# A change to a kernel

A Trainium2 kernel in Tile. Each change is traced through the code before it is run; then its result is given, and at the end why.

## The inputs

From the reference program:

~~~python
D_MODEL = 1024
BATCH = 1
SEQ = 256
DEPTH = 2
D_MIX = D_MODEL
HEAD_DIM = 64
N_FOX_HEADS = 4
N_GMLP_GROUPS = 4
N_NSA_HEADS = 4
N_NSA_KV = 1
N_POOL_GROUPS = 4
W_FOX = N_FOX_HEADS * HEAD_DIM
W_GMLP = N_GMLP_GROUPS * HEAD_DIM
W_NSA = N_NSA_HEADS * HEAD_DIM
W_POOL = N_POOL_GROUPS * HEAD_DIM
W_NSA_KV = N_NSA_KV * HEAD_DIM
IN_SPLITS = (W_FOX, W_FOX, W_FOX, N_FOX_HEADS, W_GMLP, W_GMLP, W_NSA, W_NSA_KV, W_NSA_KV, W_NSA_KV, W_NSA_KV, W_NSA_KV, W_NSA_KV, 3 * N_NSA_HEADS, W_POOL)
N_IN = 3 * W_FOX + N_FOX_HEADS + 2 * W_GMLP + W_NSA + 6 * W_NSA_KV + 3 * N_NSA_HEADS + W_POOL
D_FF = 2816
ROPE_THETA = 500000.0
ROPE_DIM = HEAD_DIM // 4
Q_BLOCK = 128
NSA_Q_BLOCK = 64
GMLP_CHUNK = 128
CMP_LEN = 32
CMP_STRIDE = 16
CMP_HIDDEN = 256
SEL_LEN = 64
SEL_TOP = 16
WINDOW = 512
POOL_SIZES = (2, 4, 8, 16)
FFN_RES_WEIGHT = 0.5
EPS = 1e-6
NEG_INF = -1e30
SEL_FORCE = 1e3
kernel_name = 'hybrid_fox_gmlp_nsa_pool_macaron'
F32 = jnp.float32
~~~

The reference program's inputs, by name, type and shape:

~~~text
x: float32 [1, 256, 1024]
ffn1_norm: float32 [2, 1024]
ffn1_w1: float32 [2, 1024, 2816]
ffn1_w3: float32 [2, 1024, 2816]
ffn1_w2: float32 [2, 2816, 1024]
mix_norm: float32 [2, 1024]
w_in: float32 [2, 1024, 2192]
w_out: float32 [2, 1024, 1024]
fox_f_bias: float32 [2, 4]
fox_q_norm: float32 [2, 64]
fox_k_norm: float32 [2, 64]
gmlp_v_norm: float32 [2, 256]
gmlp_w_s: float32 [2, 4, 128, 128]
gmlp_b_s: float32 [2, 4, 128]
nsa_q_norm: float32 [2, 64]
nsa_kc_norm: float32 [2, 64]
nsa_ks_norm: float32 [2, 64]
nsa_kw_norm: float32 [2, 64]
nsa_cmp_pos_k: float32 [2, 32, 64]
nsa_cmp_k_w1: float32 [2, 2048, 256]
nsa_cmp_k_w2: float32 [2, 256, 64]
nsa_cmp_pos_v: float32 [2, 32, 64]
nsa_cmp_v_w1: float32 [2, 2048, 256]
nsa_cmp_v_w2: float32 [2, 256, 64]
nsa_gate_bias: float32 [2, 12]
pool_w: float32 [2, 4, 64, 64]
pool_scale: float32 [2, 256]
ffn2_norm: float32 [2, 1024]
ffn2_w1: float32 [2, 1024, 2816]
ffn2_w3: float32 [2, 1024, 2816]
ffn2_w2: float32 [2, 2816, 1024]
~~~

## The kernel

This version passes the check below. Parts that the changes do not touch are left out, as marked.

~~~python
from types import SimpleNamespace
import numpy as np
import concourse.bass as bass
import concourse.tile as tile
from concourse import mybir
from concourse._compat import with_exitstack
F32 = mybir.dt.float32
F32R = mybir.dt.float32r
AF = mybir.ActivationFunctionType
ALU = mybir.AluOpType
AX = mybir.AxisListType
PSUM = bass.MemoryType.PSUM
L = 2
T = 256
D = 1024
DFF = 2816
NM = DFF // 128
EPS = 1e-6
NEG = -1e30
NC = 15
NTILES = 35
_COLS = {}
_o = 0
for _n, _w in (("fq", 256), ("fk", 256), ("fv", 256), ("ff", 4), ("gu", 256), ("gv", 256), ("nq", 256),
               ("kc", 64), ("vc", 64), ("ks", 64), ("vs", 64), ("kw", 64), ("vw", 64), ("ng", 12), ("pz", 256)):
    _COLS[_n] = (_o, _w)
    _o += _w
NIN = _o
_GROUPS = {"A": ("kc", "vc", "gv"), "B": ("nq", "ks", "kw"), "D": ("fv", "vs", "vw", "ff", "ng"), "C": ("fq", "fk")}
_GW = {g: sum(_COLS[n][1] for n in ns) for g, ns in _GROUPS.items()}
_KORD = (2, 3, 6, 7, 4, 5, 0, 1)
def _offsets(items):
    at, o = {}, 0
    for n, w in items:
        at[n] = (o, w)
        o += w
    return at, o
_PAR, _NPAR = _offsets((("mix_g", 8), ("ffn2_g", 8), ("fgq", 1), ("fgk", 1), ("ngain", 384),
                        ("gvn", 256), ("bs", 256), ("bias16", 16), ("pos", 32), ("pscale", 2), ("kcn", 64),
                        ("cw2", 256), ("wsT", 512), ("pw", 256)))
_CON, _NCON = _offsets((("mask", 256),
                        ("rope", 64), ("crope", 32), ("cmask", 32), ("crow", 2), ("eighth", 14),
                        ("band", 1088), ("stack", 16)))
@with_exitstack
def tile_macaron(ctx, tc, xT, g0, const0, consts, params, w13, w2, wA, wB, wD, wC, wE, wcmp, wo, out):
    nc = tc.nc
    def pool(name, bufs, **kw):
        return ctx.enter_context(tc.tile_pool(name=name, bufs=bufs, **kw))
# ... lines 49 to 52 left out
    at = pool("at", 6)
    w1p = pool("w1p", 1)
    tiles = pool("tiles", NTILES)
    banks = pool("banks", 8, space=PSUM)
    def bank_a():
        a = banks.tile([128, 512], F32, name="a", tag="bank")
        return a
    def bank_h():
        h = banks.tile([128, 512], F32, name="h", tag="bank")
        return h
    def s2():
        s = tiles.tile([128, 512], F32, name="s", tag="tile")
        return s
    def halves(s):
        return s.rearrange("p (a n) -> p a n", a=2)
    def split(src, n, cuts=2, loads=1):
        h = spl.tile([128, 2048], F32R)
        lo = spl.tile([128, 2048], F32R)
        r = raws.tile([128, 2048], F32)
        def part(a, b):
            nc.sync.dma_start(r[:, a:b], src[:, a:b])
            for i in range(a, b, n // cuts):
                c = slice(i, min(i + n // cuts, b))
                nc.scalar.activation(h[:, c], r[:, c], AF.Copy)
                nc.vector.tensor_tensor(lo[:, c], r[:, c], h[:, c].bitcast(F32), op=ALU.subtract)
        for i in range(loads):
            part(n * i // loads, n * (i + 1) // loads)
        return (h[:, :n], lo[:, :n]) if loads else (h[:, :n], lo[:, :n], part)
    def split_scaled(src, scale, n=T):
        hl = tiles.tile([128, 2 * n], F32R, name="hl", tag="tile")
        th, tl = hl[:, :n], hl[:, n:]
        if scale is None:
            nc.scalar.activation(th, src, AF.Copy)
            nc.vector.tensor_tensor(tl, src, th.bitcast(F32), op=ALU.subtract)
        else:
            nc.scalar.activation(th, src, AF.Copy, scale=scale)
            nc.vector.scalar_tensor_tensor(tl, src, scale, th.bitcast(F32), op0=ALU.mult, op1=ALU.subtract)
        return th, tl, hl
    def mm3(o, wgt, mov, start, stop):
        nc.tensor.matmul(o, wgt[0], mov[0], start=start, stop=False)
        nc.tensor.matmul(o, wgt[0], mov[1], start=False, stop=False)
        return nc.tensor.matmul(o, wgt[1], mov[0], start=False, stop=stop)
    def mm2(o, wgt, mov, start, stop):
        nc.tensor.matmul(o, wgt[0], mov[2], start=start, stop=False)
        return nc.tensor.matmul(o[:, :T], wgt[1], mov[0], start=False, stop=stop)
    g0t = const.tile([128, 8 * L], F32)
    x = const.tile([128, 8, T], F32)
# ... lines 100 to 105 left out
    for _ in range(5):
        nc.tensor.matmul(hot[:, :256], idle[:, :128], idle, start=True, stop=True)
    c0t = const.tile([128, 384], F32)
    cst = const.tile([128, _NCON], F32)
    ident, tri1 = c0t[:, 0:128], c0t[:, 128:384]
    tri, ones = tri1[:, 0:128], tri1[:, 128:256]
    def C(name, p=128):
        o, w = _CON[name]
        return cst[0:p, o:o + w]
    mhalf = const.tile([128, 16], F32)
    nc.vector.memset(mhalf, -0.5)
    mask = C("mask")
    kcz = const.tile([128, 2, 16], F32)
    vbd = const.tile([128, 2, 128], F32)
    pcm = const.tile([128, 8, 32], F32)
# ... lines 121 to 123 left out
    def inv_rms(ss, n, width, p=128):
        ms = wk.tile([128, 16], F32)
        nc.gpsimd.tensor_scalar(ms[:p, :width], ss, 1.0 / n, EPS, op0=ALU.mult, op1=ALU.add)
        iv = wk.tile([128, 16], F32)
        nc.gpsimd.tensor_tensor(iv[:p, :width], ms[:p, :width], mhalf[:p, :width], op=ALU.pow)
        return iv[:p, :width]
    class Norm:
        def __init__(self, gain):
            self.gain, self.xs, self.sq = gain, [], []
        def chunk(self, k):
            self.operand(k)
            self.square(k)
        def operand(self, k):
            self.xs.append(split_scaled(x[:, k, :], self.gain[:, k:k + 1]))
        def square(self, k):
            if k % 2:
                j = s2()
                nc.scalar.activation(j, x[:, k - 1:k + 1, :].rearrange("p a n -> p (a n)"), AF.Square)
                self.sq.append(j)
            if k % 4 == 3:
                b, a = self.sq.pop(), self.sq.pop()
                nc.gpsimd.tensor_tensor(a, a, b, op=ALU.add)
                self.sq.append(a)
        def total(self):
            a, b = self.sq
            nc.gpsimd.tensor_tensor(a, a, b, op=ALU.add)
            nc.gpsimd.tensor_tensor(a[:, 0:T], a[:, 0:T], a[:, T:2 * T], op=ALU.add)
            self.sq = [a]
        def rstd(self):
            a, = self.sq
            p = bank_h()
            for t in range(2):
                nc.tensor.matmul(p[:, t:t + 1], a[:, 128 * t:128 * t + 128], ones[:, 0:1], start=True, stop=True)
            ms = wk.tile([128, 2], F32)
            nc.vector.tensor_scalar(ms, p[:, 0:2], 1.0 / D, EPS, op0=ALU.mult, op1=ALU.add)
            rs = wk.tile([128, 2], F32)
            nc.gpsimd.tensor_tensor(rs, ms, mhalf[:, 0:2], op=ALU.pow)
            return rs
    def finish(k, accs, factor, norm):
        for acc in accs:
            nc.vector.scalar_tensor_tensor(x[:, k, :], acc, factor, x[:, k, :], op0=ALU.mult, op1=ALU.add)
        if norm is not None:
            norm.chunk(k)
        else:
            nc.sync.dma_start(out[:, k, :], x[:, k, :])
    def bcast_rows(rstd):
        p = bank_h()
        for t in range(2):
            nc.tensor.transpose(p[:, 128 * t:128 * t + 128], rstd[:, t:t + 1].to_broadcast([128, 128]), ident)
        rb = wk.tile([128, T], F32)
        nc.vector.tensor_copy(rb, p[:, :T])
        return rb
    def ffn(l, f, norm, gain, at_step):
# ... lines 177 to 179 left out
        w13s, hid, w2s, st = {}, {}, {}, {}
        def up_products(m, k):
            h, lo = w13s[m]
            for j in range(2):
                c = slice(256 * k + 128 * j, 256 * k + 128 * j + 128)
                ins = mm2(st[m][j], (h[:, c], lo[:, c]), norm.xs[k], k == 0, k == 7)
            return ins
# ... lines 187 to 211 left out
        def up(m, mid={}):
            w13s[m] = split(w13[l, f, m], 2048, cuts=4 if m < 3 else 2, loads=2 if first and m == 2 else 1)
            for fn in at_step.get(m, ()):
                fn()
            st[m] = [bank_h(), bank_h()]
            for k in range(8):
                ins = up_products(m, k)
                if k in mid:
                    with tc.issue_after(ins.ins):
                        mid[k]()
        def act(m):
            hr = halves(s2())
            for j in range(2):
                nc.scalar.activation(hr[:, j, :], st[m][j][:, T:], AF.Copy)
                nc.vector.tensor_tensor(hr[:, j, :], st[m][j][:, :T], hr[:, j, :], op=ALU.add)
            nc.vector.tensor_tensor(hr, hr, st["rb"].unsqueeze(1).to_broadcast([128, 2, T]), op=ALU.mult)
            gt = hr[:, 0, :]
            nc.scalar.activation(gt, gt, AF.Silu)
            nc.vector.tensor_tensor(gt, gt, hr[:, 1, :], op=ALU.mult)
            hid[m] = split_scaled(gt, None)
        def w2_slot(i):
            w2s[i] = split(w2[l, f, i], 2048, cuts=2)
        def down(c):
            acc = bank_a()
            for m in range(NM):
                i, o = divmod(NM * c + m, 16)
                if i not in w2s:
                    w2_slot(i)
                s = slice(128 * o, 128 * o + 128)
                mm2(acc, (w2s[i][0][:, s], w2s[i][1][:, s]), hid[m], m == 0, m == NM - 1)
            return halves(acc)
        def sums():
            st["rstd"] = norm.rstd()
        def rows():
            st["rb"] = bcast_rows(st["rstd"])
            act(0)
            act(1)
        for m in range(NM):
            if not (first and m < 2):
                up(m, ({5: sums, 7: rows} if first else {3: rows}) if m == 2 else {})
            elif m == 0:
                up_first()
            if m == 1 and not first:
                norm.total()
                sums()
            if m > 1:
                act(m)
        nxt = None if gain is None else Norm(gain)
        for c in range(8):
            acc = down(c)
            finish(c, (acc[:, 0, :], acc[:, 1, :]), 0.5, nxt)
        return nxt
    def mixer(l, norm, par):
        def Pm(name, p=128):
            o, w = _PAR[name]
            return par[0:p, o:o + w]
        xs = norm.xs
        oT = {}
        e = SimpleNamespace()
        def scales():
            norm.total()
            e.rstd = norm.rstd()
            rs8 = wk.tile([128, 2, 14], F32)
            for t in range(2):
                nc.gpsimd.tensor_scalar(rs8[:, t, :], C("eighth"), e.rstd[:, t:t + 1], None, op0=ALU.mult)
            e.rs8 = rs8
        def project(wg, n, ps):
            for q in range(2):
                h, lo = split(wg[q], 4 * n)
                for kk in range(4):
                    k = 4 * q + kk
                    s = slice(n * kk, n * kk + n)
                    for t in range(2):
                        tok = slice(128 * t, 128 * t + 128)
                        mm3(ps[t][:, :n], (xs[k][0][:, tok], xs[k][1][:, tok]), (h[:, s], lo[:, s]), k == 0, k == 7)
                    yield
        def projected(wg, n):
            ps = [bank_a(), bank_a()]
            for _ in project(wg, n, ps):
                pass
            return ps
        def head_scales(ps, nh, width, col):
            hs = wk.tile([128, 2, 8], F32)
            for t in range(2):
                sq = s2()
                nc.scalar.activation(sq[:, :width], ps[t][:, :width], AF.Square, scale=e.rstd[:, t:t + 1])
                nc.vector.tensor_reduce(hs[:, t, :nh], sq[:, :width].rearrange("p (h d) -> p h d", d=64),
                                        op=ALU.add, axis=AX.X)
            hi = wk.tile([128, 2, 8], F32)
            nc.gpsimd.tensor_scalar(hi[:, :, :nh], hs[:, :, :nh], 1.0 / 64, EPS, op0=ALU.mult, op1=ALU.add)
            hr = wk.tile([128, 2, 8], F32, name="hrt")
            nc.gpsimd.tensor_tensor(hr[:, :, :nh], hi[:, :, :nh],
                                    mhalf.rearrange("p (a b) -> p a b", a=2)[:, :, :nh], op=ALU.pow)
            ht = wk.tile([128, 2, 8], F32)
            nc.gpsimd.tensor_tensor(ht[:, :, :nh], hr[:, :, :nh], e.rs8[:, :, col:col + nh], op=ALU.mult)
            return ht
        def head_norm(ps, ht, nh, width):
            nt = [s2(), s2()]
            for t in range(2):
                nc.vector.tensor_tensor(nt[t][:, :width].rearrange("p (h d) -> p h d", d=64),
                                        ps[t][:, :width].rearrange("p (h d) -> p h d", d=64),
                                        ht[:, t, :nh].unsqueeze(2).to_broadcast([128, nh, 64]), op=ALU.mult)
            return nt
        def transposed(blocks):
            p = bank_h()
            for i, b in enumerate(blocks):
                nc.tensor.transpose(p[:, 128 * i:128 * i + 128], b, ident)
            return halves(p)
        def a_proj():
            e.pA = projected(wA[l], 384)
        def a_evac():
            kcv = halves(s2())
            gv = halves(s2())
            for t in range(2):
                nc.scalar.activation(kcv[:, t, 0:128], e.pA[t][:, 0:128], AF.Copy, scale=e.rstd[:, t:t + 1])
                nc.vector.tensor_scalar(kcv[:, t, 128:192], e.pA[t][:, 0:64], e.rstd[:, t:t + 1], None, op0=ALU.mult)
                nc.scalar.activation(gv[:, t, :], e.pA[t][:, 128:384], AF.Gelu_apprx_tanh, scale=e.rstd[:, t:t + 1])
            e.kcv, e.gv = kcv, gv
        def cmp_windows():
            pk = transposed([e.kcv[:, t, 64 * a:64 * a + 128] for a in range(2) for t in range(2)])
            pos = Pm("pos").rearrange("p (a s) -> p a s", a=2)
            e.blk, e.hid = [], {}
            for a in range(2):
                blk = s2()
                nc.gpsimd.memset(blk, 0.0)
                blk = blk.rearrange("p (s n) -> p s n", s=16)
                for par2 in range(2):
                    rows = slice(64 * par2, 64 * par2 + 64)
                    src = pk[rows, a ^ par2, :].rearrange("p (n l) -> p l n", l=16)[:, par2::2, :]
                    for half in range(2):
                        pp = slice(8 * half, 8 * half + 8)
                        nc.vector.tensor_tensor(blk[rows, pp, 0:NC], src[:, :, half:half + NC],
                                                pos[rows, a, pp].unsqueeze(2).to_broadcast([64, 8, NC]), op=ALU.add)
                e.blk.append(blk)
        def cmp_hidden(a, q):
            if q == 0:
                e.hid[a] = bank_h()
            p = e.hid[a]
            r = raws.tile([128, 2048], F32)
            nc.sync.dma_start(r, wcmp[l, a, q])
            for s in range(8):
                i = s % 4
                nc.tensor.matmul(p[32 * i:32 * i + 32, 0:256], e.blk[a][:, 8 * q + s, :], r[:, 256 * s:256 * s + 256],
                                 start=q == 0 and s < 4, stop=q == 1 and s >= 4)
            if q == 1:
                hid = s2()[:, 0:256]
                nc.vector.tensor_copy(hid, p[:, 0:256])
                e.hid[a] = hid
        def cmp_gelu(a):
            hid = e.hid[a]
            p = bank_h().rearrange("p (h n) -> p h n", h=2)
            for hb in range(2):
                nc.tensor.matmul(p[:, hb, 0:NC], hid[:, 128 * hb:128 * hb + 128], C("stack")[:, 0:NC],
                                 start=True, stop=True)
            if a == 0:
                ch = w1p.tile([128, 2, 16], F32)
                nc.scalar.activation(ch[:, :, 0:NC], p[:, :, 0:NC], AF.Gelu_apprx_tanh)
                e.ch = ch
            else:
                chv = w1p.tile([128, 2, 4, 32], F32)
                nc.gpsimd.memset(chv, 0.0)
                for hb in range(2):
                    e.gelu = nc.scalar.activation(chv[:, hb, :, 0:NC], p[:, hb, 0:NC].unsqueeze(1).to_broadcast([128, 4, NC]),
                                         AF.Gelu_apprx_tanh)
                e.chv = chv
        def cmp_out():
            cw2 = Pm("cw2").rearrange("p (a h d) -> p a h d", a=2, h=2)
            pv = bank_h()
            for hb in range(2):
                nc.tensor.matmul(pv[:, 0:64], e.chv[:, hb].rearrange("p g n -> p (g n)"), cw2[:, 1, hb, :],
                                 start=hb == 0, stop=hb == 1)
            for g in range(4):
                rows = slice(32 * g, 32 * g + 32)
                nc.vector.tensor_copy(vbd[rows, g // 2, 64 * (g % 2):64 * (g % 2) + 64], pv[rows, 0:64])
            pkc = bank_h()
            for hb in range(2):
                nc.tensor.matmul(pkc[0:NC, 0:64], e.ch[:, hb, 0:NC], cw2[:, 0, hb, :], start=hb == 0, stop=hb == 1)
            kss = wk.tile([128, 1], F32)
            kcn = w1p.tile([16, 128], F32)
            nc.scalar.activation(kcn[0:NC, 64:128], pkc[0:NC, 0:64], AF.Square, accum_out=kss[0:NC, :])
            kiv = inv_rms(kss[0:NC, :], 64, 1, NC)
            nc.vector.scalar_tensor_tensor(kcn[0:NC, 0:64], pkc[0:NC, 0:64], kiv, Pm("kcn", NC), op0=ALU.mult,
                                           op1=ALU.mult)
            cr = C("crope", NC).rearrange("p (a c) -> p a c", a=2)
            ct = w1p.tile([16, 32], F32)
            nc.vector.tensor_tensor(ct[0:NC, 0:16], kcn[0:NC, 0:16], cr[:, 0, :], op=ALU.mult)
            nc.vector.tensor_tensor(ct[0:NC, 16:24], kcn[0:NC, 8:16], cr[:, 1, 0:8], op=ALU.mult)
            nc.vector.tensor_tensor(ct[0:NC, 24:32], kcn[0:NC, 0:8], cr[:, 1, 8:16], op=ALU.mult)
            nc.vector.tensor_tensor(kcn[0:NC, 0:16], ct[0:NC, 0:16], ct[0:NC, 16:32], op=ALU.add)
            nc.vector.tensor_copy(kcn[0:NC, 64:128], kcn[0:NC, 0:64])
            e.kcn = kcn
        def cmp_keys():
            p = bank_h()
            nc.tensor.transpose(p[:, 0:NC], e.kcn[0:NC, :], ident[0:NC, 0:NC])
            for par2 in range(2):
                rows = slice(64 * par2, 64 * par2 + 64)
                nc.vector.tensor_copy(kcz[rows, par2, 0:NC], p[rows, 0:NC])
        def u_proj():
            h, lo = split(wE[l, 0], 2048)
            pu = halves(bank_h())
            for c in range(2):
                for k in range(8):
                    s = slice(256 * k + 128 * c, 256 * k + 128 * c + 128)
                    mm3(pu[:, c, :], (h[:, s], lo[:, s]), xs[k], k == 0, k == 7)
            e.pu = pu
        def u_evac():
            rb = bcast_rows(e.rstd)
            uT = halves(s2())
            nc.vector.tensor_tensor(uT, e.pu, rb.unsqueeze(1).to_broadcast([128, 2, 256]), op=ALU.mult)
            nc.scalar.activation(uT, uT, AF.Gelu_apprx_tanh)
            e.uT = uT
        def gate_norm():
            gsq = halves(s2())
            nc.scalar.activation(gsq, e.gv, AF.Square)
            gss = wk.tile([128, 8], F32)
            nc.vector.tensor_reduce(gss, gsq.rearrange("p t (g d) -> p (t g) d", d=64), op=ALU.add, axis=AX.X)
            giv = inv_rms(gss, 64, 8)
            gvn = halves(s2())
            nc.vector.tensor_tensor(gvn.rearrange("p t (g d) -> p (t g) d", d=64),
                                    e.gv.rearrange("p t (g d) -> p (t g) d", d=64),
                                    giv.unsqueeze(2).to_broadcast([128, 8, 64]), op=ALU.mult)
            nc.vector.tensor_tensor(gvn, gvn, Pm("gvn").unsqueeze(1).to_broadcast([128, 2, 256]), op=ALU.mult)
            e.gvn = gvn
        def gate_weights():
            wsT = s2().rearrange("p (g t) -> p g t", g=4)
            nc.vector.tensor_tensor(wsT, Pm("wsT").rearrange("p (g t) -> p g t", g=4),
                                    tri.unsqueeze(1).to_broadcast([128, 4, 128]), op=ALU.mult)
            e.wsT = wsT
        def gate_mix():
            pg = halves(bank_h())
            for t in range(2):
                for g in range(4):
                    rows = slice(64 * (g % 2), 64 * (g % 2) + 64)
                    nc.tensor.matmul(pg[rows, g // 2, 128 * t:128 * t + 128], e.gvn[:, t, 64 * g:64 * g + 64],
                                     e.wsT[:, g, :], start=True, stop=True)
            go = halves(s2())
            bs = Pm("bs").rearrange("p (c n) -> p c n", c=2)
            for c in range(2):
                nc.vector.tensor_tensor(go[:, c, :].rearrange("p (t n) -> p t n", t=2),
                                        pg[:, c, :].rearrange("p (t n) -> p t n", t=2),
                                        bs[:, c, :].unsqueeze(1).to_broadcast([128, 2, 128]), op=ALU.add)
            nc.vector.tensor_tensor(go, go, e.uT, op=ALU.mult)
            for c in range(2):
                oT[2 + c] = split_scaled(go[:, c, :], None)
        def z_proj():
            h, lo = split(wE[l, 1], 2048)
            pz = halves(bank_h())
            for t in range(2):
                tok = slice(128 * t, 128 * t + 128)
                for k in range(8):
                    s = slice(256 * k, 256 * k + 256)
                    mm3(pz[:, t, :], (xs[k][0][:, tok], xs[k][1][:, tok]), (h[:, s], lo[:, s]), k == 0, k == 7)
            z = halves(s2())
            for t in range(2):
                nc.scalar.activation(z[:, t, :], pz[:, t, :], AF.Copy, scale=e.rstd[:, t:t + 1])
            e.z = z
        def pool_mix():
            band = C("band").rearrange("p (g n) -> p g n", g=4)
            pp = halves(bank_h())
            for g in range(4):
                o = pp[64 * (g % 2):64 * (g % 2) + 64, g // 2, :]
                zg = slice(64 * g, 64 * g + 64)
                nc.tensor.matmul(o[:, 0:128], e.z[:, 0, zg], band[:, g, 0:128], start=True, stop=False)
                nc.tensor.matmul(o[:, 128:256], e.z[:, 1, zg], band[:, g, 128:256], start=False, stop=False)
                nc.tensor.matmul(o[:, 128:144], e.z[:, 0, zg], band[:, g, 256:272], start=False, stop=True)
            po = halves(s2())
            nc.scalar.activation(po, pp, AF.Copy)
            e.po = po
        def pool_out():
            pw = Pm("pw").rearrange("p (c e) -> p c e", c=2)
            py = halves(bank_h())
            for c in range(2):
                nc.tensor.matmul(py[:, c, :], pw[:, c, :], e.po[:, c, :], start=True, stop=True)
            for c in range(2):
                oT[6 + c] = split_scaled(py[:, c, :], Pm("pscale")[:, c:c + 1])
        def b_proj():
            e.pB = projected(wB[l], 384)
        def b_stats():
            e.hB = head_scales(e.pB, 6, 384, 8)
        def b_post():
            nt = head_norm(e.pB, e.hB, 6, 384)
            nqk = w1p.tile([128, 2, 448], F32)
            nq = nqk[:, :, 0:384].rearrange("p t (h d) -> p t h d", d=64)
            for t in range(2):
                nc.vector.tensor_tensor(nqk[:, t, 0:384], nt[t][:, 0:384], Pm("ngain"), op=ALU.mult)
            ra = w1p.tile([128, 2, 6, 16], F32)
            rc = w1p.tile([128, 2, 6, 16], F32)
            def tab(i, c0, c1):
                return rope[:, i, :, c0:c1].unsqueeze(2).to_broadcast([128, 2, 6, c1 - c0])
            nc.vector.tensor_tensor(ra, nq[:, :, :, 0:16], tab(0, 0, 16), op=ALU.mult)
            nc.vector.tensor_tensor(rc[:, :, :, 0:8], nq[:, :, :, 8:16], tab(1, 0, 8), op=ALU.mult)
            nc.vector.tensor_tensor(rc[:, :, :, 8:16], nq[:, :, :, 0:8], tab(1, 8, 16), op=ALU.mult)
            nc.vector.tensor_tensor(nq[:, :, :, 0:16], ra, rc, op=ALU.add)
            nc.vector.tensor_copy(nqk[:, :, 384:448], nqk[:, :, 256:320])
            e.nqk = nqk
        def b_heads():
            nqT, nkT = halves(s2()), halves(s2())
            p = transposed([e.nqk[:, t, 128 * i:128 * i + 128] for i in range(2) for t in range(2)])
            nc.scalar.activation(nqT, p, AF.Copy)
            p = transposed([e.nqk[:, t, 256 + 64 * i:384 + 64 * i] for i in range(2) for t in range(2)])
            nc.scalar.activation(nkT, p, AF.Copy)
            e.nqT, e.nkT = nqT, nkT
        def d_proj():
            e.pD = projected(wD[l], 400)
        def d_post():
            v = [s2(), s2()]
            gl = w1p.tile([128, 2, 16], F32)
            for t in range(2):
                nc.vector.scalar_tensor_tensor(gl[:, t, :], e.pD[t][:, 384:400], e.rstd[:, t:t + 1], Pm("bias16"),
                                               op0=ALU.mult, op1=ALU.add)
                nc.scalar.activation(v[t][:, 0:384], e.pD[t][:, 0:384], AF.Copy, scale=e.rstd[:, t:t + 1])
            e.v, e.gl = v, gl
        def gates():
            gate = w1p.tile([128, 2, 12], F32)
            with tc.issue_after(e.gelu.ins):
                tables = nc.scalar.preload_act_table_set("natural_log_exp_and_others")
            with tc.issue_after(tables.ins):
                nc.scalar.activation(gate, e.gl[:, :, 4:16], AF.Exp, scale=-1.0)
            nc.vector.tensor_scalar(gate, gate, 1.0, None, op0=ALU.add)
            nc.vector.reciprocal(gate, gate)
            zf = e.gl[:, :, 0:4]
            lf = w1p.tile([128, 2, 4], F32)
            nc.vector.scalar_tensor_tensor(lf, zf, -1.0, zf, op0=ALU.mult, op1=ALU.min)
            nc.scalar.activation(lf, lf, AF.Exp)
            nc.scalar.activation(lf, lf, AF.Ln, bias=1.0)
            nc.vector.scalar_tensor_tensor(lf, zf, 0.0, lf, op0=ALU.min, op1=ALU.subtract)
            e.lf, e.g4 = lf, gate.rearrange("p t (h b) -> p t h b", b=3)
        def forget_sums():
            pc = bank_h()
            nc.tensor.matmul(pc[:, 0:4], tri, e.lf[:, 0, :], start=True, stop=True)
            nc.tensor.matmul(pc[:, 4:8], ones, e.lf[:, 0, :], start=True, stop=False)
            nc.tensor.matmul(pc[:, 4:8], tri, e.lf[:, 1, :], start=False, stop=True)
            ncc = wk.tile([128, 2, 4], F32)
            nc.vector.tensor_scalar(ncc.rearrange("p t h -> p (t h)"), pc[:, 0:8], -1.0, None, op0=ALU.mult)
            e.ncc = ncc
        def fox_bias(pair):
            p = halves(bank_h())
            for i in range(2):
                for t in range(2):
                    nc.tensor.transpose(p[:, i, 128 * t:128 * t + 128],
                                        e.ncc[:, t, 2 * pair + i:2 * pair + i + 1].to_broadcast([128, 128]), ident)
            b0, b1 = halves(s2()), halves(s2())
            nc.vector.tensor_tensor(b0[:, :, 0:128], p[:, :, 0:128], mask[:, 128:256].unsqueeze(1)
                                    .to_broadcast([128, 2, 128]), op=ALU.add)
            nc.vector.tensor_tensor(b1, p, mask.unsqueeze(1).to_broadcast([128, 2, 256]), op=ALU.add)
            e.bias = [(b0[:, i, 0:128], b1[:, i, :]) for i in range(2)]
        def c_proj():
            e.pC = [bank_a(), bank_a()]
            yield from project(wC[l], 512, e.pC)
        def c_stats():
            e.hC = head_scales(e.pC, 8, 512, 0)
        def c_post():
            e.fqk = head_norm(e.pC, e.hC, 8, 512)
        def c_heads():
            fqT, fkT = halves(s2()), halves(s2())
            p = transposed([e.fqk[t][:, 128 * i:128 * i + 128] for i in range(2) for t in range(2)])
            nc.scalar.activation(fqT, p, AF.Copy, scale=Pm("fgq"))
            p = transposed([e.fqk[t][:, 256 + 128 * i:384 + 128 * i] for i in range(2) for t in range(2)])
            nc.scalar.activation(fkT, p, AF.Copy, scale=Pm("fgk"))
            e.fqT, e.fkT = fqT, fkT
        def cmp_scores():
            p = bank_h()
            for t in range(2):
                for pair in range(2):
                    o = 32 * (2 * t + pair)
                    nc.tensor.matmul(p[:, o:o + 32].rearrange("p (a n) -> p a n", a=2)[:, :, 0:NC],
                                     e.nqT[:, pair, 128 * t:128 * t + 128], kcz[:, :, 0:NC], start=True, stop=True)
            sc = w1p.tile([128, 2, 4, 16], F32)
            nc.vector.tensor_tensor(sc[:, :, :, 0:NC],
                                    p[:, 0:128].rearrange("p (t h n) -> p t h n", t=2, h=4)[:, :, :, 0:NC],
                                    C("cmask").rearrange("p (t n) -> p t n", t=2)[:, :, 0:NC].unsqueeze(2)
                                    .to_broadcast([128, 2, 4, NC]), op=ALU.add)
            sc8 = sc.rearrange("p t h n -> p (t h) n")[:, :, 0:NC]
            cmx = wk.tile([128, 8], F32)
            nc.vector.tensor_reduce(cmx, sc8, op=ALU.max, axis=AX.X)
            nc.vector.tensor_tensor(sc8, sc8, cmx.unsqueeze(2).to_broadcast([128, 8, NC]), op=ALU.subtract)
            nc.scalar.activation(sc8, sc8, AF.Exp)
            csm = wk.tile([128, 8], F32)
            nc.vector.tensor_reduce(csm, sc8, op=ALU.add, axis=AX.X)
            crv = wk.tile([128, 2, 4], F32)
            nc.vector.reciprocal(crv.rearrange("p t h -> p (t h)"), csm)
            nc.vector.tensor_tensor(crv, crv, e.g4[:, :, :, 0], op=ALU.mult)
            nc.vector.tensor_tensor(crv, crv, C("crow").unsqueeze(2).to_broadcast([128, 2, 4]), op=ALU.mult)
            nc.vector.tensor_tensor(pcm[:, :, 0:NC], sc8,
                                    crv.rearrange("p t h -> p (t h)").unsqueeze(2).to_broadcast([128, 8, NC]),
                                    op=ALU.mult)
        def cmp_weights():
            p = bank_h()
            for t in range(2):
                nc.tensor.transpose(p[:, 128 * t:128 * t + 128],
                                    pcm[:, 4 * t:4 * t + 4, :].rearrange("p h n -> p (h n)"), ident)
            pcT = w1p.tile([128, 256], F32)
            nc.scalar.activation(pcT, p[:, 0:256], AF.Copy)
            e.pcT = pcT
        half_rows = (slice(0, 64), slice(64, 128))
        tcols = (slice(0, 128), slice(128, 384))
        def scores(jb):
            q, ks = jb.qk()
            if jb.branch is None:
                fox_bias(jb.pair)
            s = [bank_h(), bank_h()]
            for t, c in enumerate(tcols):
                for i, rows in enumerate(half_rows):
                    nc.tensor.matmul(s[i][:, c], q[rows, 128 * t:128 * t + 128], ks[i][rows, 0:128 * t + 128],
                                     start=True, stop=True)
            bias = e.bias if jb.branch is None else [(mask[:, 128:256], mask)] * 2
            jb.s = [s2(), s2()]
            jb.sm = at.tile([128, 2, 2], F32, name="sm")
            nm = at.tile([128, 2, 2], F32, name="nm")
            for i in range(2):
                for t, c in enumerate(tcols):
                    nc.vector.tensor_tensor_reduce(out=jb.s[i][:, c], in0=s[i][:, c], in1=bias[i][t], op0=ALU.add,
                                                   op1=ALU.min, scale=-1.0, scalar=3e38, accum_out=nm[:, t, i:i + 1])
                    nc.scalar.activation(jb.s[i][:, c], jb.s[i][:, c], AF.Exp, scale=-1.0, bias=nm[:, t, i:i + 1],
                                         accum_out=jb.sm[:, t, i:i + 1])
        def weights(jb):
            rv = at.tile([128, 2, 2], F32, name="rv")
            nc.vector.reciprocal(rv, jb.sm)
            if jb.branch is not None:
                nc.vector.tensor_tensor(rv, rv, e.g4[:, :, 2 * jb.pair:2 * jb.pair + 2, jb.branch], op=ALU.mult)
            jb.pT = []
            for i in range(2):
                for t, c in enumerate(tcols):
                    nc.vector.tensor_scalar(jb.s[i][:, c], jb.s[i][:, c], rv[:, t, i:i + 1], None, op0=ALU.mult)
                p = bank_h()
                for n in range(3):
                    nc.tensor.transpose(p[:, 128 * n:128 * n + 128], jb.s[i][:, 128 * n:128 * n + 128], ident)
                pT = s2()
                nc.scalar.activation(pT[:, 0:384], p[:, 0:384], AF.Copy)
                jb.pT.append(pT)
        def values(jb):
            if jb.branch != 2:
                e.acc[jb.pair] = bank_a()
            acc = e.acc[jb.pair]
            for tj, c, o in ((0, slice(0, 256), 0), (1, slice(256, 384), 128)):
                for i, rows in enumerate(half_rows):
                    nc.tensor.matmul(acc[rows, o:256], e.v[tj][:, jb.v[i]:jb.v[i] + 64], jb.pT[i][:, c],
                                     start=jb.branch != 2 and tj == 0, stop=jb.branch is None and tj == 1)
        def done(jb):
            acc = e.acc[jb.pair]
            if jb.branch is not None:
                nc.tensor.matmul(acc[:, 0:256], vbd[:, jb.pair, :], e.pcT, start=False, stop=True)
            oT[jb.pair + (0 if jb.branch is None else 4)] = split_scaled(acc[:, 0:256], None)
        e.acc = {}
        jobs = [SimpleNamespace(pair=pair, branch=br, v=(192 + 64 * br,) * 2,
                                qk=lambda pair=pair, br=br: (e.nqT[:, pair, :], (e.nkT[:, br - 1, :], e.nkT[:, 2 - br, :])))
                for pair in range(2) for br in (1, 2)]
        jobs += [SimpleNamespace(pair=pair, branch=None, v=(128 * pair, 128 * pair + 64),
                                 qk=lambda pair=pair: (e.fqT[:, pair, :], (e.fkT[:, pair, :],) * 2))
                 for pair in range(2)]
        def out_part(d, q, accs):
            h, lo = split(wo[l, d, q], 2048)
            for kk in range(4):
                for c in range(4):
                    s = slice(512 * kk + 128 * c, 512 * kk + 128 * c + 128)
                    mm3(accs[c // 2][:, c % 2, :], (h[:, s], lo[:, s]), oT[_KORD[4 * q + kk]],
                        q == 0 and kk == 0 and c % 2 == 0, q == 1 and kk == 3 and c % 2 == 1)
                    yield
        def fill(gen, n):
            for _ in range(n):
                next(gen, None)
        gate_weights()
        a_proj()
        scales()
        a_evac()
        u_proj()
        cmp_windows()
        cmp_hidden(0, 0)
        u_evac()
        d_proj()
        gate_norm()
        cmp_hidden(0, 1)
        d_post()
        cmp_hidden(1, 0)
        cmp_gelu(0)
        b_proj()
        b_stats()
        cmp_hidden(1, 1)
        b_post()
        z_proj()
        cmp_gelu(1)
        gates()
        b_heads()
        cq = c_proj()
        scores(jobs[0])
        gate_mix()
        fill(cq, 3)
        cmp_out()
        scores(jobs[1])
        fill(cq, 2)
        weights(jobs[0])
        forget_sums()
        cmp_keys()
        fill(cq, 4)
        c_stats()
        scores(jobs[2])
        weights(jobs[1])
        values(jobs[0])
        pool_mix()
        c_post()
        cmp_scores()
        scores(jobs[3])
        weights(jobs[2])
        values(jobs[1])
        c_heads()
        pool_out()
        cmp_weights()
        scores(jobs[4])
        weights(jobs[3])
        done(jobs[1])
        values(jobs[2])
        wacc = [halves(bank_a()), halves(bank_a())]
        w00 = out_part(0, 0, wacc)
        fill(w00, 5)
        scores(jobs[5])
        weights(jobs[4])
        values(jobs[3])
        done(jobs[3])
        fill(w00, 6)
        weights(jobs[5])
        values(jobs[4])
        done(jobs[4])
        fill(w00, 6)
        wacc1 = [halves(bank_a()), halves(bank_a())]
        w10 = out_part(1, 0, wacc1)
        fill(w10, 8)
        values(jobs[5])
        done(jobs[5])
        fill(w10, 9)
        nxt = Norm(Pm("ffn2_g"))
        for d, accs in ((0, wacc), (1, wacc1)):
            for _ in out_part(d, 1, accs):
                pass
            for c in range(4):
                finish(4 * d + c, (accs[c // 2][:, c % 2, :],), 1.0, nxt)
        return nxt
    norm = None
    for l in range(L):
        par = const.tile([128, _NPAR], F32, name="par")
        steps = {6: [lambda: nc.sync.dma_start(par, params[l])]}
        if l == 0:
            steps[1] = [lambda: nc.sync.dma_start(c0t, const0)]
            steps[10] = [lambda: nc.sync.dma_start(cst, consts)]
        o, w = _PAR["mix_g"]
        norm = ffn(l, 0, norm, par[:, o:o + w], steps)
        norm = mixer(l, norm, par)
        norm = ffn(l, 1, norm, None if l == L - 1 else g0t[:, 8 * l + 8:8 * l + 16], {})
def _constants():
    f = np.float32
    s, t = np.arange(128)[:, None], np.arange(128)[None, :]
    c = {}
    c["mask"] = np.concatenate([np.zeros((128, 128)), np.where(t <= s, 0.0, NEG)], 1)
    first = np.concatenate([np.eye(128), s <= t, np.ones((128, 128))], 1).astype(f)
    inv = f(500000.0) ** (-np.arange(8, dtype=f) * f(2.0) / f(16))
    def tables(pos):
        ang = (pos.astype(f)[:, None] * inv[None, :]).astype(np.float64)
        return np.concatenate([np.cos(ang)] * 2, 1), np.concatenate([-np.sin(ang), np.sin(ang)], 1)
    co, si = tables(np.arange(T))
    c["rope"] = np.stack([co.reshape(2, 128, 16), si.reshape(2, 128, 16)]).transpose(2, 0, 1, 3).reshape(128, 64)
    end = np.arange(NC) * 16 + 31
    co, si = tables(end)
    c["crope"] = np.zeros((128, 32))
    c["crope"][:NC] = np.concatenate([co, si], 1)
    tok = (np.arange(2)[None, :] * 128 + np.arange(128)[:, None])
    cm = np.where(end[None, None, :] <= tok[:, :, None], 0.0, NEG)
    c["cmask"] = np.concatenate([cm, np.zeros((128, 2, 1))], 2).reshape(128, 32)
    c["crow"] = (tok >= 31).astype(f)
    c["eighth"] = np.tile(np.array([0.125] * 4 + [1.0] * 4 + [0.125] * 4 + [1.0] * 2), (128, 1))
# ... lines 780 to 791 left out
def _pack(a):
# ... lines 793 to 798 left out
    p["fgq"] = np.tile(a["fox_q_norm"], (1, 2))[:, :, None]
    p["fgk"] = np.tile(a["fox_k_norm"], (1, 2))[:, :, None]
    p["ngain"] = rep(np.concatenate([np.tile(a["nsa_q_norm"], (1, 4)), a["nsa_ks_norm"], a["nsa_kw_norm"]], 1))
# ... lines 802 to 824 left out
    def group(names):
        w = rows(np.concatenate([win[n] for n in names], 2))
        return w.reshape(L, 128, 2, -1).transpose(0, 2, 1, 3)
# ... lines 828 to 843 left out
def kernel(**inputs):
# ... lines 845 to 848 left out
    for name, a in _pack(inputs).items():
        a = np.ascontiguousarray(a)
        arrays[f"in_{name}_dram"] = a
        args.append(nc.dram_tensor(f"in_{name}_dram", a.shape, mybir.dt.from_np(a.dtype), kind="ExternalInput").ap())
    args.append(nc.dram_tensor("out_0_dram", (128, 8, T), F32, kind="ExternalOutput").ap())
# ... lines 854 to 858 left out
~~~

## The check

Each version is built for the chip and then run in the instruction-level simulator with its race detector on. The run must end, and the outputs must be finite and agree with the reference within bounds. A version can fail by a data race, a semaphore race, a deadlock, NaN or inf, wrong values, a read of memory that it has not written, or a refusal by the build. The simulator fills memory that was never written with NaN and refuses most reads of bytes that still belong to an earlier tile. Tile gives a tile its slot at its first write; tiles of one tag take their slots in the order in which the code first writes them, while other ready work may be reordered; a deadlock over slots is found when the kernel is built.

## Change 1, to the kernel above

~~~diff
--- before.py
+++ after.py
@@ -28,7 +28,7 @@
 NIN = _o
 _GROUPS = {"A": ("kc", "vc", "gv"), "B": ("nq", "ks", "kw"), "D": ("fv", "vs", "vw", "ff", "ng"), "C": ("fq", "fk")}
 _GW = {g: sum(_COLS[n][1] for n in ns) for g, ns in _GROUPS.items()}
-_KORD = (2, 3, 6, 7, 4, 5, 0, 1)
+_KORD = (2, 3, 6, 7, 0, 1, 4, 5)
 def _offsets(items):
     at, o = {}, 0
     for n, w in items:
@@ -275,7 +275,8 @@
             for t in range(2):
                 nc.gpsimd.tensor_scalar(rs8[:, t, :], C("eighth"), e.rstd[:, t:t + 1], None, op0=ALU.mult)
             e.rs8 = rs8
-        def project(wg, n, ps):
+        def project(wg, n):
+            ps = [bank_a(), bank_a()]
             for q in range(2):
                 h, lo = split(wg[q], 4 * n)
                 for kk in range(4):
@@ -284,11 +285,6 @@
                     for t in range(2):
                         tok = slice(128 * t, 128 * t + 128)
                         mm3(ps[t][:, :n], (xs[k][0][:, tok], xs[k][1][:, tok]), (h[:, s], lo[:, s]), k == 0, k == 7)
-                    yield
-        def projected(wg, n):
-            ps = [bank_a(), bank_a()]
-            for _ in project(wg, n, ps):
-                pass
             return ps
         def head_scales(ps, nh, width, col):
             hs = wk.tile([128, 2, 8], F32)
@@ -318,7 +314,7 @@
                 nc.tensor.transpose(p[:, 128 * i:128 * i + 128], b, ident)
             return halves(p)
         def a_proj():
-            e.pA = projected(wA[l], 384)
+            e.pA = project(wA[l], 384)
         def a_evac():
             kcv = halves(s2())
             gv = halves(s2())
@@ -357,23 +353,27 @@
                 hid = s2()[:, 0:256]
                 nc.vector.tensor_copy(hid, p[:, 0:256])
                 e.hid[a] = hid
-        def cmp_gelu(a):
-            hid = e.hid[a]
-            p = bank_h().rearrange("p (h n) -> p h n", h=2)
+        def cmp_gelu():
+            x = bank_h()[:, 0:64].rearrange("p (a h n) -> p a h n", a=2, h=2)[:, :, :, 0:NC]
+            for a in range(2):
+                for hb in range(2):
+                    nc.tensor.matmul(x[:, a, hb, :], e.hid[a][:, 128 * hb:128 * hb + 128], C("stack")[:, 0:NC],
+                                     start=True, stop=True)
+            g = w1p.tile([128, 2, 2, 16], F32, name="g")[:, :, :, 0:NC]
+            nc.scalar.activation(g, x, AF.Square)
+            nc.vector.tensor_scalar(g, g, 0.044715, 1.0, op0=ALU.mult, op1=ALU.add)
+            nc.vector.tensor_tensor(g, x, g, op=ALU.mult)
+            nc.scalar.activation(g, g, AF.Exp, scale=-1.5957691216057308)
+            nc.vector.tensor_scalar(g, g, 1e30, 1.0, op0=ALU.min, op1=ALU.add)
+            nc.vector.reciprocal(g, g)
+            ch = w1p.tile([128, 2, 16], F32)
+            nc.vector.tensor_tensor(ch[:, :, 0:NC], x[:, 0], g[:, 0], op=ALU.mult)
+            chv = w1p.tile([128, 2, 4, 32], F32)
+            nc.gpsimd.memset(chv, 0.0)
             for hb in range(2):
-                nc.tensor.matmul(p[:, hb, 0:NC], hid[:, 128 * hb:128 * hb + 128], C("stack")[:, 0:NC],
-                                 start=True, stop=True)
-            if a == 0:
-                ch = w1p.tile([128, 2, 16], F32)
-                nc.scalar.activation(ch[:, :, 0:NC], p[:, :, 0:NC], AF.Gelu_apprx_tanh)
-                e.ch = ch
-            else:
-                chv = w1p.tile([128, 2, 4, 32], F32)
-                nc.gpsimd.memset(chv, 0.0)
-                for hb in range(2):
-                    e.gelu = nc.scalar.activation(chv[:, hb, :, 0:NC], p[:, hb, 0:NC].unsqueeze(1).to_broadcast([128, 4, NC]),
-                                         AF.Gelu_apprx_tanh)
-                e.chv = chv
+                nc.vector.tensor_tensor(chv[:, hb, :, 0:NC], x[:, 1, hb].unsqueeze(1).to_broadcast([128, 4, NC]),
+                                        g[:, 1, hb].unsqueeze(1).to_broadcast([128, 4, NC]), op=ALU.mult)
+            e.ch, e.chv = ch, chv
         def cmp_out():
             cw2 = Pm("cw2").rearrange("p (a h d) -> p a h d", a=2, h=2)
             pv = bank_h()
@@ -418,7 +418,7 @@
             rb = bcast_rows(e.rstd)
             uT = halves(s2())
             nc.vector.tensor_tensor(uT, e.pu, rb.unsqueeze(1).to_broadcast([128, 2, 256]), op=ALU.mult)
-            nc.scalar.activation(uT, uT, AF.Gelu_apprx_tanh)
+            e.gelu = nc.scalar.activation(uT, uT, AF.Gelu_apprx_tanh)
             e.uT = uT
         def gate_norm():
             gsq = halves(s2())
@@ -485,7 +485,7 @@
             for c in range(2):
                 oT[6 + c] = split_scaled(py[:, c, :], Pm("pscale")[:, c:c + 1])
         def b_proj():
-            e.pB = projected(wB[l], 384)
+            e.pB = project(wB[l], 384)
         def b_stats():
             e.hB = head_scales(e.pB, 6, 384, 8)
         def b_post():
@@ -512,7 +512,7 @@
             nc.scalar.activation(nkT, p, AF.Copy)
             e.nqT, e.nkT = nqT, nkT
         def d_proj():
-            e.pD = projected(wD[l], 400)
+            e.pD = project(wD[l], 400)
         def d_post():
             v = [s2(), s2()]
             gl = w1p.tile([128, 2, 16], F32)
@@ -525,15 +525,15 @@
             gate = w1p.tile([128, 2, 12], F32)
             with tc.issue_after(e.gelu.ins):
                 tables = nc.scalar.preload_act_table_set("natural_log_exp_and_others")
-            with tc.issue_after(tables.ins):
-                nc.scalar.activation(gate, e.gl[:, :, 4:16], AF.Exp, scale=-1.0)
-            nc.vector.tensor_scalar(gate, gate, 1.0, None, op0=ALU.add)
-            nc.vector.reciprocal(gate, gate)
             zf = e.gl[:, :, 0:4]
             lf = w1p.tile([128, 2, 4], F32)
             nc.vector.scalar_tensor_tensor(lf, zf, -1.0, zf, op0=ALU.mult, op1=ALU.min)
-            nc.scalar.activation(lf, lf, AF.Exp)
-            nc.scalar.activation(lf, lf, AF.Ln, bias=1.0)
+            with tc.issue_after(tables.ins):
+                nc.scalar.activation(gate, e.gl[:, :, 4:16], AF.Exp, scale=-1.0)
+                nc.scalar.activation(lf, lf, AF.Exp)
+                nc.scalar.activation(lf, lf, AF.Ln, bias=1.0)
+            nc.vector.tensor_scalar(gate, gate, 1.0, None, op0=ALU.add)
+            nc.vector.reciprocal(gate, gate)
             nc.vector.scalar_tensor_tensor(lf, zf, 0.0, lf, op0=ALU.min, op1=ALU.subtract)
             e.lf, e.g4 = lf, gate.rearrange("p t (h b) -> p t h b", b=3)
         def forget_sums():
@@ -556,8 +556,7 @@
             nc.vector.tensor_tensor(b1, p, mask.unsqueeze(1).to_broadcast([128, 2, 256]), op=ALU.add)
             e.bias = [(b0[:, i, 0:128], b1[:, i, :]) for i in range(2)]
         def c_proj():
-            e.pC = [bank_a(), bank_a()]
-            yield from project(wC[l], 512, e.pC)
+            e.pC = project(wC[l], 512)
         def c_stats():
             e.hC = head_scales(e.pC, 8, 512, 0)
         def c_post():
@@ -661,88 +660,88 @@
                  for pair in range(2)]
         def out_part(d, q, accs):
             h, lo = split(wo[l, d, q], 2048)
-            for kk in range(4):
-                for c in range(4):
-                    s = slice(512 * kk + 128 * c, 512 * kk + 128 * c + 128)
-                    mm3(accs[c // 2][:, c % 2, :], (h[:, s], lo[:, s]), oT[_KORD[4 * q + kk]],
-                        q == 0 and kk == 0 and c % 2 == 0, q == 1 and kk == 3 and c % 2 == 1)
-                    yield
-        def fill(gen, n):
+            for c, kk in [(c, kk) for k2 in (0, 2) for c in range(4) for kk in (k2, k2 + 1)]:
+                s = slice(512 * kk + 128 * c, 512 * kk + 128 * c + 128)
+                mm3(accs[c // 2][:, c % 2, :], (h[:, s], lo[:, s]), oT[_KORD[4 * q + kk]],
+                    q == 0 and kk == 0 and c % 2 == 0, q == 1 and kk == 3 and c % 2 == 1)
+                yield
+        def fill(gen, n=16):
             for _ in range(n):
                 next(gen, None)
+        N0, N1, N2, N3, F0, F1 = jobs
         gate_weights()
         a_proj()
         scales()
         a_evac()
         u_proj()
+        u_evac()
         cmp_windows()
-        cmp_hidden(0, 0)
-        u_evac()
         d_proj()
         gate_norm()
-        cmp_hidden(0, 1)
         d_post()
-        cmp_hidden(1, 0)
-        cmp_gelu(0)
+        gates()
+        c_proj()
+        c_stats()
+        forget_sums()
         b_proj()
+        c_post()
         b_stats()
-        cmp_hidden(1, 1)
+        cmp_hidden(0, 0)
+        c_heads()
+        scores(F0)
         b_post()
         z_proj()
-        cmp_gelu(1)
-        gates()
+        scores(F1)
+        cmp_hidden(0, 1)
+        weights(F0)
+        gate_mix()
+        cmp_hidden(1, 0)
         b_heads()
-        cq = c_proj()
-        scores(jobs[0])
-        gate_mix()
-        fill(cq, 3)
+        pool_mix()
+        values(F0)
+        scores(N0)
+        weights(F1)
+        cmp_hidden(1, 1)
+        pool_out()
+        done(F0)
+        scores(N1)
+        cmp_gelu()
+        values(F1)
+        done(F1)
+        wacc = [halves(bank_a()), halves(bank_a())]
+        w00, w01 = out_part(0, 0, wacc), out_part(0, 1, wacc)
+        fill(w00, 4)
+        weights(N0)
+        fill(w00, 4)
         cmp_out()
-        scores(jobs[1])
-        fill(cq, 2)
-        weights(jobs[0])
-        forget_sums()
+        scores(N2)
+        values(N0)
+        fill(w00, 4)
+        weights(N1)
+        fill(w00)
         cmp_keys()
-        fill(cq, 4)
-        c_stats()
-        scores(jobs[2])
-        weights(jobs[1])
-        values(jobs[0])
-        pool_mix()
-        c_post()
+        scores(N3)
+        values(N1)
+        fill(w01, 4)
+        weights(N2)
         cmp_scores()
-        scores(jobs[3])
-        weights(jobs[2])
-        values(jobs[1])
-        c_heads()
-        pool_out()
+        fill(w01, 4)
+        wacc1 = [halves(bank_a()), halves(bank_a())]
+        w10, w11 = out_part(1, 0, wacc1), out_part(1, 1, wacc1)
+        fill(w10, 4)
+        values(N2)
+        weights(N3)
+        fill(w10, 6)
         cmp_weights()
-        scores(jobs[4])
-        weights(jobs[3])
-        done(jobs[1])
-        values(jobs[2])
-        wacc = [halves(bank_a()), halves(bank_a())]
-        w00 = out_part(0, 0, wacc)
-        fill(w00, 5)
-        scores(jobs[5])
-        weights(jobs[4])
-        values(jobs[3])
-        done(jobs[3])
-        fill(w00, 6)
-        weights(jobs[5])
-        values(jobs[4])
-        done(jobs[4])
-        fill(w00, 6)
-        wacc1 = [halves(bank_a()), halves(bank_a())]
-        w10 = out_part(1, 0, wacc1)
-        fill(w10, 8)
-        values(jobs[5])
-        done(jobs[5])
-        fill(w10, 9)
+        fill(w10)
+        values(N3)
+        done(N1)
+        done(N3)
+        fill(w11, 8)
         nxt = Norm(Pm("ffn2_g"))
-        for d, accs in ((0, wacc), (1, wacc1)):
-            for _ in out_part(d, 1, accs):
-                pass
+        for d, gen, accs in ((0, w01, wacc), (1, w11, wacc1)):
             for c in range(4):
+                fill(gen, 2)
                 finish(4 * d + c, (accs[c // 2][:, c % 2, :],), 1.0, nxt)
         return nxt
     norm = None
~~~

### Trace

1. The diff, hunk by hunk.
- `_KORD`: the last four entries become 0, 1, 4, 5.
- `project`: no longer a generator; it allocates its own two banks; `projected` is removed.
- `cmp_gelu`: one call for both branches, a new `w1p` tile `g`, one bank `x`, and gelu written out as a sigmoid.
- `u_evac`: records `e.gelu`.
- `b_proj`, `d_proj`, `c_proj`: call `project`.
- `gates`: both `Exp` and the `Ln` placed under `issue_after(tables.ins)`.
- `out_part`: new order over `c, kk`. `fill`: default of 16.
- Schedule: the fox jobs go first, the output parts are interleaved, and the last `finish` runs after every two products.

2. `_KORD`. Does the weight side follow? `out_part` reads `oT[_KORD[4 * q + kk]]`; the packing of `wo` is in the left-out part of `_pack`. The constant is module-wide and the printed reader is consistent within itself; nothing more can be said. Readiness: q=0 takes oT[2], oT[3] (`gate_mix`) and oT[6], oT[7] (`pool_out`), both before `fill(w00, 4)`. q=1 takes oT[0], oT[1] for the first eight yields, set by `done(F0)` and `done(F1)`, and then oT[4], oT[5].

3. Does any generator run past what is ready? `w01` gets 4+4=8 yields before `done(N1)`: the k2=0 half, kk 0 and 1 only. `w11` gets 8 after `done(N3)`. `w00` gets 4+4+4 and then `fill(w00)` ends it; `w10` gets 4+6 and then the rest. The final loop draws 2 per c, so 8 remain and 8 are drawn. Every product is issued.

4. PSUM flags in the new order. Bank accs[0] at q=0: c=0, kk=0 has start and clears the bank's bits; c=0, kk=1 adds; c=1, kk=0 has start False, finds its columns clear and overwrites; c=1, kk=1 adds. c=2 repeats this in accs[1]. The last product of a bank, c=1, kk=3, carries stop. This is the idiom the Trainium skill's PSUM page describes: `first_mm` only on the first matmul in the bank, with disjoint columns.

5. `finish` of c=0 now reads `accs[0][:, 0, :]` before c=1's last two products. Is that half complete? `fill(gen, 2)` issued c=0, kk=2 and 3, its last products. Stop has not been given on the bank, but that PSUM page says last_mm has no effect and that a synchronised read of a partial sum mid-group is allowed. Tile orders the VectorE read against the later TensorE writes by bank, so neither collision nor stale data follows.

6. `cmp_gelu` operands. `x` is [128,2,2,15] in one bank; four matmuls with start and stop write all of it. `g` is [128,2,2,15], first written by `Square(x)`. Each later two-input VectorE op takes one PSUM input (`x`) and one SBUF input (`g`), which is legal. The local name `x` shadows the residual only inside this function. `chv` is zeroed in full and then written in columns 0:15 of each group; `ch` is written in 0:NC, which is what `cmp_out` reads.

7. Its arithmetic: u = x(1 + 0.044715x²); exp(-1.59577u); min with 1e30, plus 1, reciprocal, times x. That is x·sigmoid(2·0.79788·u), equal to the tanh form. An overflow of the exponential would need u below about -55; the min clamps it in any case.

8. Sources of `cmp_gelu`: `e.hid[0]` becomes an SBUF tile at `cmp_hidden(0, 1)` and `e.hid[1]` at `cmp_hidden(1, 1)`; both precede the call. `e.blk` is made in `cmp_windows`, earlier still.

9. `gates`. `e.gelu` is now set in `u_evac`, called before `gates`; `e.gl` comes from `d_post`, also before. The `Exp` on `lf` reads the preceding VectorE write, and the added edges point to an earlier ScalarE instruction, so no cycle forms.

10. Order of the other names. `forget_sums` (ncc) precedes `scores(F0)`; `c_post` and `c_heads` precede it too. `e.bias` is consumed inside each fox `scores`. `b_post` precedes `b_heads`, which precedes `scores(N0)`. `cmp_out` and `cmp_keys` precede `cmp_scores`, then `cmp_weights`, then `done(N1)`. `e.acc` is keyed by pair: does N0 overwrite F0's entry early? `done(F0)` and `done(F1)` run before `values(N0)` and `values(N2)`, so each entry is read first.

11. Banks, eight slots, in code order. After `b_proj`: pC 2 + pB 2 = 4. At `scores(F0)`: pB 2 + hid 1 + fox bias 1 + s 2, at most 6. At `scores(N0)`: hid 1 + acc 1 + 2 = 4. At `scores(N3)`: wacc 2 + acc 1 + 2 = 5. At `weights(N3)`: wacc 2 + wacc1 2 + acc 2 + 1 = 7. `cmp_weights` is also 7. The pool is never exceeded.

12. Tag `tile`, 35 slots. Mixer start: xs 8 + squares 2 + wsT 1 = 11. After `cmp_windows`: xs 8, wsT, gv, uT, blk 2 = 13. After `d_post`: 15. Through `c_heads`: 19. `scores(F0)`: at most 17+4 = 21. `b_post`: 21. `z_proj` then frees xs. Demand stays far below 35.

13. The other pools. `at` holds 6 per tag and at most about three `sm` are live. In `wk`, C's `ht` is consumed by `c_post` before `b_stats` allocates B's. `w1p` grows by 2·2·16·4 = 256 bytes for `g`. `spl`: w01 stays half used while w10 is loaded, and again while w11 is, after w10 has finished: two live pairs. The depth of `spl` is left out; with two or more slots drawn from a free pool this proceeds.

14. `project` without `yield`: all four callers take its return value, and `[:, :n]` with n = 384, 400 or 512 fits one bank. It has no remaining iterator user; `cq` is gone from the schedule.

15. Weighing: no fault appears on the printed lines. The riskiest new access is the read of one half of an output bank while the other half is still accumulating; it is closed by `fill(gen, 2)` finishing column c first, and by bank-level ordering. Remaining doubt sits in the unseen depth of `spl` and the unseen `wo` packing. The forecast is a pass.

Verdict before the run: it passes the check (chance of passing: 77 in 100).

### Result

The version produced NaN or inf.

~~~text
NonfiniteError: dt.float32@g_2609_set:[[64, 128], [16, 4], [1, 15]]_acted has 46 nonfinite elements, 0.5989583333333334%
~~~

## Trying a fix

The message names `g` of `cmp_gelu` after an activation wrote it: 128·4·15 = 7680 elements, of which 46 are nonfinite, the printed 0.59896 %. `AF.Square` would need inputs near 1e19, so the writer is `nc.scalar.activation(g, g, AF.Exp, scale=-1.5957691216057308)`. Its operand is u = x(1 + 0.044715x²); at x near -10.1, u is about -56, the exponent passes 88.7 and fp32 `Exp` gives inf. Step 7 met this overflow but relied on `min` with 1e30, which runs only after the inf has been written. Change 1 set this off by replacing `AF.Gelu_apprx_tanh`. A repair can bound u from below before `Exp`; that keeps the exponential form and makes the later `min` needless. The other printed new `Exp` placement, on `lf`, has arguments at most zero.

~~~diff
--- before.py
+++ after.py
@@ -364,6 +364,7 @@
             nc.vector.tensor_scalar(g, g, 0.044715, 1.0, op0=ALU.mult, op1=ALU.add)
             nc.vector.tensor_tensor(g, x, g, op=ALU.mult)
+            nc.vector.tensor_scalar(g, g, -40.0, None, op0=ALU.max)
             nc.scalar.activation(g, g, AF.Exp, scale=-1.5957691216057308)
-            nc.vector.tensor_scalar(g, g, 1e30, 1.0, op0=ALU.min, op1=ALU.add)
+            nc.vector.tensor_scalar(g, g, 1.0, None, op0=ALU.add)
             nc.vector.reciprocal(g, g)
             ch = w1p.tile([128, 2, 16], F32)
~~~

With u at least -40, the exponent is at most 63.9 and `Exp` at most about 6e27, so every written value is finite. Where the bound acts, the sigmoid is about 2e-28 and the product stays negligible beside the reference. The patch takes no tile or bank and adds one VectorE instruction in place. Left over are faults that the stop may have hidden: the unseen `wo` packing, the early half-bank `finish`, and accuracy. These weigh less than the evidence for a pass. Chance of passing: 88 in 100.

The patched version stopped with an error in the simulator.

~~~text
RuntimeError: Attempt to read from psum tensor a_2631 but that data is in the middle of an accumulation group. 
~~~

### A second try, on top of the first

The run shows no nonfinite `g` any more: the first fault is gone, and another one that it hid now shows. The message refuses a read of PSUM tensor `a_2631` inside an open accumulation group. `a` is the name that `bank_a` gives, and likely this is the first bank of `wacc`. Its group starts at c=0, kk=0 of q=0; only c=1, kk=3 of q=1 gives `stop`. Change 1's last loop calls `fill(gen, 2)`, which issues c=0, kk=2 and 3, and `finish` then reads `accs[0][:, 0, :]` with c=1's two products still due. The same happens at c=2 and in `wacc1`. A repair can issue both columns of a bank before either read. An early `stop` at c=0 would misstate a group that still accumulates.

~~~diff
--- before.py
+++ after.py
@@ -743,5 +743,6 @@
         for d, gen, accs in ((0, w01, wacc), (1, w11, wacc1)):
             for c in range(4):
-                fill(gen, 2)
+                if c % 2 == 0:
+                    fill(gen, 4)
                 finish(4 * d + c, (accs[c // 2][:, c % 2, :],), 1.0, nxt)
         return nxt
~~~

Four yields at c=0 reach c=1, kk=3 and its `stop` before either half of `accs[0]` is read; four at c=2 do so for `accs[1]`. Both generators hold eight yields there, so the counts close exactly. No tile, bank or load moves, since `w01` and `w11` have already split their weights, so no new slot wait arises. What remains is a fault still hidden behind this stop, such as the unseen `wo` packing or accuracy, which seems less likely than a pass. Chance of passing: 89 in 100.

The patched version passed the check.

The run confirms both patches together; the second was tested only on top of the first, and the patched version was not run on a chip. It cures both faults as the check sees them. It gives up the per-column `finish`: column c=0 is now read only after c=1's two products are issued, and likewise in each later pair. The interleaved schedule and the written-out gelu stay. The run does not confirm which bank `a_2631` was. The second patch meets a rule of the check; it mends nothing that a chip is known to get wrong, since the hardware allows a synchronised read in mid-group.

## Why change 1 failed

The check lists NaN or inf apart from wrong values, and the first message was raised on an intermediate tile, so a later instruction cannot excuse an inf already written. Before the change `AF.Gelu_apprx_tanh` stored only its bounded gate times x, and no exponential. The gate was numerically about zero either way, so likely only the simulator's check objects there, and a chip might well give the right values (not run).

The second rule: the simulator refuses a read of PSUM data that belongs to an accumulation group still open, even of a column whose own products are complete. Both columns of an output bank share one group, opened by the first and closed by the second. The old loop drained `out_part(d, 1, accs)` before the `finish` calls of the same `d`, so no read met an open group. Trace step 5 rested on what the Trainium skill's PSUM page allows on hardware, a synchronised read in mid-group; the check is stricter.

The trace in hindsight. Step 7 found the threshold, "would need u below about -55", and closed the suspicion with "the min clamps it in any case". It did not ask whether the value, once written by the Exp, is itself a failure. The constant 1e30 shows that a very large value was expected there, and x near -10 is a modest size for an unnormalised hidden value. The input values are not printed, so certainty was not available, but the risk was.

Step 5 saw that "Stop has not been given on the bank" and let the read through on a rule of the hardware. The printed `stop` expression and `fill(gen, 2)` place the read in an open group; whether the simulator accepts that was a separate question, left unasked. Step 15 rightly ranked this access as the riskiest and then called it closed, and it did not carry the overflow forward.

Step 12 also concluded "far below 35" without tallying the attention jobs after `scores(F0)`; this did not decide the case.

To carry over. When a built-in activation is rewritten with Exp and the exponent can pass about 88.7, bound it before the Exp: under a check that fails Inf on the way, a clamp on the result comes one instruction too late. Likewise, under this check, with matmuls called as in this kernel, read a column of a shared PSUM bank only after the stop of the group it belongs to, even where the hardware would allow an earlier read.
